# A change to a kernel

A Trainium2 kernel in Tile for eight cores. Each change is traced through the code before it is run; then its result is given, and at the end why.

## The inputs

From the reference program:

~~~python
D_MODEL = 1024
BATCH = 1
SEQ = 512
DEPTH = 1
N_META = 16
BLOCK_Q = 128
DIFF_HEADS = 8
DIFF_HEAD_DIM = 64
DIFF_V_DIM = 2 * DIFF_HEAD_DIM
DIFF_QK = DIFF_HEADS * 2 * DIFF_HEAD_DIM
DIFF_WIDTH = DIFF_HEADS * DIFF_V_DIM
SB_HEADS = 16
SB_HEAD_DIM = 64
SB_WIDTH = SB_HEADS * SB_HEAD_DIM
IN_SIZES = [DIFF_QK, DIFF_QK, DIFF_WIDTH, DIFF_WIDTH,
            SB_WIDTH, SB_WIDTH, SB_WIDTH, SB_WIDTH,
            D_MODEL, D_MODEL]
IN_OFFSETS = [int(v) for v in np.cumsum(IN_SIZES)[:-1]]
N_IN = int(sum(IN_SIZES))
DN_ALPHA = (2.0 * DEPTH) ** 0.25
DN_BETA = (8.0 * DEPTH) ** -0.25
LN_EPS = 1e-5
RMS_EPS = 1e-5
kernel_name = 'hybrid_diffattn_stickbreaking_gated_merge'
_drawn_inputs = setup_float32
def setup_float32(seed: int = 0) -> dict:
    key = jax.random.key(0)
    ks = jax.random.split(key, 14)
    f32 = jnp.float32
    x = jax.random.normal(ks[0], (BATCH, SEQ, D_MODEL), f32)
    meta_tokens = jax.random.normal(ks[1], (N_META, D_MODEL), f32)
    emb_ln_g = 1.0 + 0.02 * jax.random.normal(ks[2], (D_MODEL,), f32)
    emb_ln_b = 0.02 * jax.random.normal(ks[3], (D_MODEL,), f32)
    col_scale = np.concatenate([np.full((n,), DN_BETA if i in (2, 6) else 1.0, np.float32)
                                for i, n in enumerate(IN_SIZES)])
    w_in = jax.random.normal(ks[4], (DEPTH, D_MODEL, N_IN), f32) * (D_MODEL ** -0.5) * jnp.asarray(col_scale)
    b_gate = 0.01 * jax.random.normal(ks[5], (DEPTH, 2, D_MODEL), f32)
    diff_lambda = 0.1 * jax.random.normal(ks[6], (DEPTH, 4, DIFF_HEAD_DIM), f32)
    diff_subln_g = 1.0 + 0.02 * jax.random.normal(ks[7], (DEPTH, DIFF_V_DIM), f32)
    w_br_diff = jax.random.normal(ks[8], (DEPTH, DIFF_WIDTH, D_MODEL), f32) * (DIFF_WIDTH ** -0.5) * DN_BETA
    w_br_sb = jax.random.normal(ks[9], (DEPTH, SB_WIDTH, D_MODEL), f32) * (SB_WIDTH ** -0.5) * DN_BETA
    w_out = jax.random.normal(ks[10], (DEPTH, D_MODEL, D_MODEL), f32) * (D_MODEL ** -0.5) * DN_BETA
    ln_g = 1.0 + 0.02 * jax.random.normal(ks[11], (DEPTH, D_MODEL), f32)
    ln_b = 0.02 * jax.random.normal(ks[12], (DEPTH, D_MODEL), f32)
    return {'x': x, 'meta_tokens': meta_tokens, 'emb_ln_g': emb_ln_g, 'emb_ln_b': emb_ln_b,
            'w_in': w_in, 'b_gate': b_gate, 'diff_lambda': diff_lambda, 'diff_subln_g': diff_subln_g,
            'w_br_diff': w_br_diff, 'w_br_sb': w_br_sb, 'w_out': w_out, 'ln_g': ln_g, 'ln_b': ln_b}
def setup_float32(seed=0):
    import zlib
    import numpy as np
    out = dict(_drawn_inputs(seed))
    spreads = {}
    factors = {'meta_tokens': 4.293,
     'emb_ln_g': 2.765,
     'emb_ln_b': 2.734,
     'b_gate': 34.679,
     'diff_lambda': 5.519,
     'diff_subln_g': 34.807,
     'ln_g': 7.984,
     'ln_b': 8.168}
    for name, (base, spread) in spreads.items():
        noise = np.random.default_rng([zlib.crc32(name.encode()), seed]).standard_normal(out[name].shape)
        drawn = base * np.exp(spread * noise) if base else spread * noise
        out[name] = __import__('jax').numpy.asarray(drawn.astype(out[name].dtype))
    for name, factor in factors.items():
        out[name] = (out[name] * factor).astype(out[name].dtype)
    return out
def setup_inputs():
    return {k: jnp.asarray(v).astype(jnp.bfloat16) for k, v in setup_float32(0).items()}
~~~

## The kernel

This version passes the check below. Lines that stand in the diff are not repeated here, as marked.

~~~python
import numpy as np
import ml_dtypes
from concourse import mybir, bass
AF = mybir.ActivationFunctionType
ALU = mybir.AluOpType
bf = mybir.dt.bfloat16
f32 = mybir.dt.float32
f32r = mybir.dt.float32r
EPS = 1e-5
ALPHA = 2.0 ** 0.25
NEG = -1e30
GROUPS = [list(range(8))]
Q0 = [max(0, 128 * j - 16) for j in range(5)]
NC = [512 - q for q in Q0]
OFF = [0, 512, 912, 1184, 1328]
def input_shard_spec():
    return {}
def _consts():
    p = np.arange(128)
    ident = np.eye(128, dtype=np.float32)
    negtri = -(p[:, None] >= p[None, :]).astype(np.float32)
    c = np.arange(144)
    mask = np.where(p[:, None] < c[None, :], 0.0, NEG).astype(np.float32)
    grp = 0.125 * (p[:, None] // 8 == p[None, :] // 8).astype(np.float32)
    blob = np.concatenate([ident, negtri, mask, grp], axis=1).astype(ml_dtypes.bfloat16)
    same = (p[:, None] % 64 == p[None, :] % 64).astype(np.float32)
    sign = np.where(p < 64, 0.5, -0.5).astype(np.float32)
    fold = np.concatenate([0.5 * same, same * sign[:, None], ident], axis=1).astype(np.float32)
    slopes = 2.0 ** (-8.0 * np.arange(1, 9) / 8)
    alibi = (slopes[:, None] * np.arange(528)[None, :]).astype(np.float32)
    return blob, fold, alibi
def kernel(tc, ins, outs):
    nc = tc.nc
    out = outs[0]
    x = ins["x"]
    pid = nc.partition_id()
    blob_h, fold_h, alibi_h = _consts()
    blob_d = nc.inline_tensor(blob_h, name="cblob")
    fold_d = nc.inline_tensor(fold_h, name="cfold")
    alibi_d = nc.inline_tensor(alibi_h, name="calibi")
    import contextlib
    es = contextlib.ExitStack()
    ET = mybir.EngineType
# ... lines 44 to 51 stand in the diff
        def ptb():
            return pp.tile([128, 1024], bf, name="p")
        xt = [sb.tile([128, 1024], bf, name=f"x{j}") for j in range(4)]
# ... lines 55 to 63 stand in the diff
        nc.scalar.dma_start(out=blob[:], in_=blob_d[:, :])
        nc.scalar.dma_start(out=rows[0:8, :], in_=ins["emb_ln_g"].rearrange("(k p) -> k p", p=128))
        ident = blob[:, 0:128]
        maskneg = blob[:, 256:400]
        wv_ = ins["w_in"][0].rearrange("(k p) (b c) -> p k b c", p=128, b=10)
        wblk = {}
        def load_w(b):
            t = sb.tile([128, 8, 128], bf, name=f"w{b}")
            nc.sync.dma_start(out=t[:], in_=wv_[:, :, b, bass.ds(pid * 128, 128)])
            wblk[b] = t
        load_w(4)
        nc.sync.dma_start(out=rows[8:16, :], in_=ins["emb_ln_b"].rearrange("(k p) -> k p", p=128))
        nc.sync.dma_start(out=rows[16:17, :], in_=ins["diff_subln_g"][:, :])
        nc.sync.dma_start(out=rows[17:19, :], in_=ins["b_gate"][0, :, bass.ds(pid * 128, 128)])
        load_w(5)
        load_w(0)
        load_w(1)
        wvt = sb.tile([128, 8, 2, 128], bf, name="wvt")
        nc.sync.dma_start(out=wvt[:, :, 1, :], in_=wv_[:, :, 6, bass.ds(pid * 128, 128)])
        nc.sync.dma_start(out=wvt[:, :, 0, :], in_=wv_[:, :, 2, bass.ds(pid * 128, 128)])
        Bt = sb.tile([128, 528], f32, name="Bt")
# ... lines 85 to 101 stand in the diff
        rowg = {}
        for nm in ("emb_ln_g", "emb_ln_b", "ln_g", "ln_b"):
            rowg[nm] = sb.tile([128, 512], bf, name="r" + nm)
        for h in range(2):
            hs = slice(64 * h, 64 * h + 64)
            cs = slice(512 * h, 512 * h + 512)
            nc.sync.dma_start(out=xr[hs, :], in_=x[0, bass.ds(pid * 64, 64), cs])
# ... lines 109 to 114 stand in the diff
        mhalf = sb.tile([128, 1], f32, name="mhalf")
        m1 = sb.tile([128, 128], f32, name="m1")
        grp = sb.tile([128, 128], f32, name="grp")
        negtri = sb.tile([128, 128], f32r, name="negtri")
        negones = sb.tile([128, 128], f32r, name="negones")
        def rsqrt_pool(dst, src, n=128, neg=False):
            e = sm.tile([128, 1], f32, name="rsq")
            nc.gpsimd.tensor_scalar(e[:n], src, -1.0 if neg else 1.0, EPS, op0=ALU.mult, op1=ALU.add)
# ... lines 123 to 135 stand in the diff
                st = sm.tile([128, 2, 6], f32, name="st")
                nc.vector.bn_stats(st[:, 0, :], xt[j][:, 0:512])
                nc.vector.bn_stats(st[:, 1, :], xt[j][:, 512:1024])
                mv = sm.tile([128, 2], f32, name="mv")
                nc.vector.bn_aggr(mv[:], st[:].rearrange("p a b -> p (a b)"))
                mean[j] = mv[:, 0:1]
                rstd[j] = sm.tile([128, 1], f32, name="rs")
                rsqrt_pool(rstd[j][:], mv[:, 1:2])
            asum = {}
            def stats_act(j):
                asum[j] = sm.tile([128, 2], f32, name="as")
                nc.scalar.activation(junk[:], xt[j][:], AF.Identity, scale=1.0 / 1024, accum_out=asum[j][:, 0:1])
                nc.scalar.activation(junk[:], xt[j][:], AF.Square, scale=1.0 / 32, accum_out=asum[j][:, 1:2])
            def stats_fin(j):
                m2 = asum[j]
                nv = sm.tile([128, 1], f32, name="nv")
                nc.vector.scalar_tensor_tensor(nv[:], m2[:, 0:1], m2[:, 0:1], m2[:, 1:2], op0=ALU.mult, op1=ALU.subtract)
                mean[j] = m2[:, 0:1]
                rstd[j] = sm.tile([128, 1], f32, name="rs")
                rsqrt_pool(rstd[j][:], nv[:], neg=True)
            xh = {}
            def apply(j):
# ... lines 158 to 225 stand in the diff
                        nc.tensor.matmul(dst_ps[:, d:d + c1 - c0], lhsT=w[:, k, :], rhs=hT[:, k, c0:c1], start=(k == 0), stop=(k == 7))
            QA, QB, QF = (16, 256, 0), (256, 528, 240), (16, 528, 0)
            KA, KB, KF, KC = (0, 256, 0), (256, 512, 256), (0, 512, 0), (512, 528, 0)
# ... lines 229 to 310 stand in the diff
        sem = dict(zip(list(ex) + ["oa"], cc.sems))
        inc = {}
        def send(nm, src):
# ... lines 314 to 431 stand in the diff
            mv = sm.tile([128, 2], f32, name="fmv")
            nc.vector.bn_aggr(mv[:], st[:])
            ps = pt()
            nc.tensor.matmul(ps[:, 0:2], lhsT=fold[:, 0:128], rhs=mv[:], start=True, stop=True)
            nc.tensor.matmul(ps[:, 2:3], lhsT=fold[:, 128:256], rhs=mv[:, 0:1], start=True, stop=True)
            md = sm.tile([128, 3], f32, name="fmd")
            nc.vector.tensor_copy(md[:], ps[:, 0:3])
            vv = sm.tile([128, 1], f32, name="fvv")
            nc.vector.scalar_tensor_tensor(vv[:], md[:, 2:3], md[:, 2:3], md[:, 1:2], op0=ALU.mult, op1=ALU.add)
# ... lines 441 to 454 stand in the diff
            p = pt()
            for cb in range(4):
                for R in range(8):
                    nc.tensor.matmul(p[:, 64 * cb:64 * cb + 64], lhsT=w[:, R, 512 * half + 128 * cb:512 * half + 128 * cb + 128], rhs=YA[:, R, :],
                                     start=(R == 0), stop=(R == 7))
            return p[:, 0:256]
        recv("ys")
# ... lines 462 to 470 stand in the diff
        for half in range(2):
            p = branch(wtail["w_br_diff"], ex["yd"], half)
            nc.vector.tensor_tensor(mdm[:, half, :], p, ex["md"][:, 4 * half:4 * half + 4, :].rearrange("p a b -> p (a b)"), op=ALU.mult)
            nc.vector.tensor_tensor(mg[:, 4 * half:4 * half + 4, :].rearrange("p a b -> p (a b)"), mdm[:, half, :], ms[:, half, :], op=ALU.add)
        for k in range(8):
            for h in range(2):
                nc.tensor.matmul(po[64 * h:64 * h + 64, :], lhsT=mg[:, k, :], rhs=wtail["w_out"][:, k, 512 * h:512 * h + 512],
                                 start=False, stop=(k == 7), skip_group_check=True)
        md, rs = fold_stats(po[:])
        zg = sb.tile([128, 512], f32, name="zg")
        nc.vector.scalar_tensor_tensor(zg[:], po[:], md[:, 0:1], rowg["ln_g"][:], op0=ALU.subtract, op1=ALU.mult)
        ob = sb.tile([128, 512], bf, name="ob")
        nc.vector.scalar_tensor_tensor(ob[:], zg[:], rs[:], rowg["ln_b"][:], op0=ALU.mult, op1=ALU.add)
        n = cc.remote_dma_broadcast_einops(oa[:], ob[:], remote_sem=sem["oa"], repeat="R p f -> S p R f")
        cc.wait_inc(sem["oa"], n, acquire=[oa[:]])
        ov = out[0].rearrange("(R r) (h c) -> h r R c", r=64, h=2)
        nc.sync.dma_start(out=ov[0], in_=oa[0:64])
        nc.scalar.dma_start(out=ov[1], in_=oa[64:128])
~~~

## The check

Each version is built for the chip and then run in the instruction-level simulator with its race detector on. The run must end, and the outputs must be finite and agree with the reference within bounds. A version can fail by a data race, a semaphore race, a deadlock, NaN or inf, wrong values, a read of memory that it has not written, or a refusal by the build. The simulator fills memory that was never written with NaN and refuses most reads of bytes that still belong to an earlier tile. Tile gives a tile its slot at its first write; tiles of one tag take their slots in the order in which the code first writes them, while other ready work may be reordered; a deadlock over slots is found when the kernel is built. The race detector takes semaphore waits and drains, with what follows from them, as order. Queue order serves between TensorE's matmuls and transposes, except in the row-tile case below; on another engine it does not order a compute instruction's write after an earlier compute instruction's read, whatever the distance. It also counts as data races, when nothing orders them, two engines on one PSUM bank and 32-partition quadrant, reads included; two matmuls from different row tiles of one tiling mode into one bank and quadrant; and two Pool instructions in which different Q7 cores both read or both write the same 16 partitions, the cores being counted from each operand's start partition. A wait on an engine's compute instruction covers its earlier compute instructions. Most reads of SBUF or PSUM bytes last written under another tensor's name are refused, padding included.

## Change 1, to the kernel above

~~~diff
--- before.py
+++ after.py
@@ -44,8 +44,8 @@
     with es:
         es.enter_context(nc.allow_non_contiguous_dma(reason="column blocks"))
         sb = es.enter_context(tc.sbuf_pool(name="sb", bufs=1))
-        wk = es.enter_context(tc.sbuf_pool(name="wk", bufs=2))
-        sm = es.enter_context(tc.sbuf_pool(name="sm", bufs=6))
+        wk = es.enter_context(tc.sbuf_pool(name="wk", bufs=3))
+        sm = es.enter_context(tc.sbuf_pool(name="sm", bufs=8))
         pp = es.enter_context(tc.psum_pool(name="pp", bufs=8))
         def pt():
             return pp.tile([128, 512], f32, name="p")
@@ -55,9 +55,9 @@
         x4 = sb.tile([128, 128], bf, name="x4")
         blob = sb.tile([128, 528], bf, name="blob")
         rows = sb.tile([19, 128], bf, name="rows")
-        nc.sync.dma_start(out=xt[0][0:16, :], in_=ins["meta_tokens"][:, :])
-        nc.sync.dma_start(out=xt[0][16:128, :], in_=x[0, 0:112, :])
-        nc.scalar.dma_start(out=xt[1][:, :], in_=x[0, 112:240, :])
+        nc.sync.dma_start(out=xt[1][:, :], in_=x[0, 112:240, :])
+        nc.scalar.dma_start(out=xt[0][0:16, :], in_=ins["meta_tokens"][:, :])
+        nc.scalar.dma_start(out=xt[0][16:128, :], in_=x[0, 0:112, :])
         nc.sync.dma_start(out=xt[2][:, :], in_=x[0, 240:368, :])
         nc.scalar.dma_start(out=xt[3][:, :], in_=x[0, 368:496, :])
         nc.sync.dma_start(out=x4[:], in_=x[0, 496:512, :].rearrange("r (k p) -> (r k) p", p=128))
@@ -85,17 +85,8 @@
         nc.sync.dma_start(out=Bt[:], in_=alibi_d[bass.ds(pid, 1), :].to_broadcast([128, 528]))
         lp = sb.tile([128, 4, 64], bf, name="lp")
         nc.sync.dma_start(out=lp[:], in_=ins["diff_lambda"][0:1].to_broadcast([128, 4, 64]))
-        for b in (7, 3, 8, 9):
-            load_w(b)
-        wtail = {}
-        for nm in ("w_br_sb", "w_br_diff", "w_out"):
-            t = sb.tile([128, 8, 1024], bf, name="t" + nm)
-            wtail[nm] = t
-        def load_tail(nm):
-            src = ins[nm][0].rearrange("(k p) c -> p k c", p=128)
-            for hh in range(2):
-                nc.sync.dma_start(out=wtail[nm][:, 4 * hh:4 * hh + 4, :], in_=src[:, 4 * hh:4 * hh + 4, :])
-        load_tail("w_br_sb")
+        load_w(3)
+        load_w(7)
         fold = sb.tile([128, 384], f32, name="fold")
         nc.sync.dma_start(out=fold[:], in_=fold_d[:, :])
         xr = sb.tile([128, 512], bf, name="xr")
@@ -109,6 +100,17 @@
             for nm in rowg:
                 v = ins[nm] if len(ins[nm].shape) == 1 else ins[nm][0]
                 nc.sync.dma_start(out=rowg[nm][hs, :], in_=v[cs].partition_broadcast(64))
+        load_w(8)
+        load_w(9)
+        wtail = {}
+        for nm in ("w_br_sb", "w_br_diff", "w_out"):
+            t = sb.tile([128, 8, 1024], bf, name="t" + nm)
+            wtail[nm] = t
+        def load_tail(nm):
+            src = ins[nm][0].rearrange("(k p) c -> p k c", p=128)
+            for hh in range(2):
+                nc.sync.dma_start(out=wtail[nm][:, 4 * hh:4 * hh + 4, :], in_=src[:, 4 * hh:4 * hh + 4, :])
+        load_tail("w_br_sb")
         load_tail("w_br_diff")
         load_tail("w_out")
         hT = sb.tile([128, 8, 528], bf, name="hT")
@@ -123,13 +125,14 @@
             nc.gpsimd.tensor_tensor(dst, e[:n], mhalf[:n], op=ALU.pow)
         warm = sb.tile([128, 512], bf, name="warm")
         nc.vector.memset(warm[:], 0.0)
-        with tc.manual_schedule(engines={ET.DVE, ET.Activation, ET.Pool, ET.PE}):
+        wact = sb.tile([128, 1], bf, name="wact")
+        es.enter_context(tc.manual_schedule(engines={ET.DVE, ET.Activation, ET.Pool, ET.PE}))
+        if True:
             nc.gpsimd.memset(mhalf[:], -0.5)
             nc.gpsimd.memset(m1[:], -1.0)
             nc.gpsimd.tensor_copy(negones[:], m1[:])
+            nc.scalar.activation(wact[:], warm[:, 0:1], AF.Softplus)
             wp = pt()
-            for i in range(8):
-                nc.tensor.matmul(wp[:], lhsT=warm[:, 0:128], rhs=warm[:], start=True, stop=True)
             mean, rstd = {}, {}
             junk = sb.tile([128, 1024], bf, name="junk")
             def stats_dve(j):
@@ -158,68 +161,74 @@
                 xh[j] = sb.tile([128, 1024], bf, name=f"xh{j}")
                 nc.vector.tensor_scalar(xh[j][:], xt[j][:], mean[j], rstd[j][:], op0=ALU.subtract, op1=ALU.mult)
             tp = {}
+            BK = [(0, 0), (1, 0), (0, 1), (1, 1), (0, 2), (1, 2), (0, 3), (2, 0)]
+            def warmup(n):
+                for _ in range(n):
+                    nc.tensor.matmul(wp[:], lhsT=warm[:, 0:128], rhs=warm[:], start=True, stop=True)
             def transp(j):
                 g = j // 2
                 if g not in tp:
-                    tp[g] = (ptb(), ptb())
+                    tp[g] = (ptb(), ptb(), ptb())
                 for k in range(8):
-                    o = 256 * (k % 4) + 128 * (j % 2)
-                    nc.tensor.transpose(tp[g][k // 4][:, o:o + 128], xh[j][:, 128 * k:128 * k + 128], ident)
-            def evac(g, k, act):
-                src = tp[g][k // 4][:, 256 * (k % 4):256 * (k % 4) + 256]
+                    b, o = BK[k]
+                    o = 256 * o + 128 * (j % 2)
+                    nc.tensor.transpose(tp[g][b][:, o:o + 128], xh[j][:, 128 * k:128 * k + 128], ident)
+            def evac(g, k):
+                b, o = BK[k]
+                src = tp[g][b][:, 256 * o:256 * o + 256]
                 dst = hT[:, k, 256 * g:256 * g + 256]
-                if act:
+                if b == 1:
                     nc.scalar.activation(dst, src, AF.Identity, bias=cols[:, 8 + k:9 + k], scale=cols[:, k:k + 1])
                 else:
                     nc.vector.tensor_scalar(dst, src, cols[:, k:k + 1], cols[:, 8 + k:9 + k], op0=ALU.mult, op1=ALU.add)
-            stats_dve(0)
-            stats_act(1)
+            warmup(15)
+            stats_act(0)
+            stats_dve(1)
             stats_dve(2)
+            apply(1)
+            transp(1)
+            warmup(3)
             nc.gpsimd.tensor_copy(grp[:], blob[:, 400:528])
-            stats_fin(1)
-            apply(0)
-            transp(0)
+            stats_dve(3)
+            stats_fin(0)
+            apply(2)
+            transp(2)
+            warmup(1)
             st4 = sm.tile([128, 6], f32, name="st4")
             nc.vector.bn_stats(st4[:], x4[:])
             mv4 = sm.tile([128, 2], f32, name="mv4")
             nc.vector.bn_aggr(mv4[:], st4[:])
+            apply(0)
+            transp(0)
             nc.vector.scalar_tensor_tensor(mv4[:, 1:2], mv4[:, 0:1], mv4[:, 0:1], mv4[:, 1:2], op0=ALU.mult, op1=ALU.add)
             ps4 = pt()
             nc.tensor.matmul(ps4[:, 0:2], lhsT=grp[:], rhs=mv4[:], start=True, stop=True)
-            rowp = ptb()
-            nc.tensor.transpose(rowp[:, 0:19], rows[:, :], ident[:19, :19])
-            apply(1)
+            rowp = tp[0][2][:, 256:275]
+            nc.tensor.transpose(rowp, rows[:, :], ident[:19, :19])
             cols = sb.tile([128, 19], f32, name="cols")
-            nc.vector.tensor_copy(cols[:], rowp[:, 0:19])
-            transp(1)
-            stats_act(3)
+            nc.vector.tensor_copy(cols[:], rowp)
+            apply(3)
+            transp(3)
+            warmup(3)
+            for k in range(8):
+                evac(0, k)
             m4 = sm.tile([128, 2], f32, name="m4")
             nc.vector.tensor_copy(m4[:], ps4[:, 0:2])
             nv4 = sm.tile([128, 1], f32, name="nv4")
             nc.vector.scalar_tensor_tensor(nv4[:], m4[:, 0:1], m4[:, 0:1], m4[:, 1:2], op0=ALU.mult, op1=ALU.subtract)
             rs4 = sm.tile([128, 1], f32, name="rs4")
             rsqrt_pool(rs4[:], nv4[:], neg=True)
-            apply(2)
-            transp(2)
-            stats_fin(3)
-            for k in (0, 2):
-                evac(0, k, False)
-                evac(0, k + 1, True)
+            for k in range(8):
+                evac(1, k)
             xh4 = sb.tile([128, 128], bf, name="xh4")
             nc.vector.tensor_scalar(xh4[:], x4[:], m4[:, 0:1], rs4[:], op0=ALU.subtract, op1=ALU.mult)
-            tp4 = ptb()
-            nc.tensor.transpose(tp4[:, 0:128], xh4[:], ident)
-            apply(3)
-            transp(3)
-            for k in (4, 6):
-                evac(0, k, False)
-                evac(0, k + 1, True)
+            tp4 = tp[1][2][:, 256:384]
             t4 = sb.tile([128, 16, 8], f32, name="t4")
-            nc.vector.tensor_tensor(t4[:], tp4[:, 0:128].rearrange("p (r k) -> p r k", k=8), cols[:, 0:8].unsqueeze(1).to_broadcast([128, 16, 8]), op=ALU.mult)
-            nc.vector.tensor_tensor(hT[:, :, 512:528].rearrange("p k r -> p r k"), t4[:], cols[:, 8:16].unsqueeze(1).to_broadcast([128, 16, 8]), op=ALU.add)
+            def last_rows():
+                nc.tensor.transpose(tp4, xh4[:], ident)
+                nc.vector.tensor_tensor(t4[:], tp4.rearrange("p (r k) -> p r k", k=8), cols[:, 0:8].unsqueeze(1).to_broadcast([128, 16, 8]), op=ALU.mult)
+                nc.vector.tensor_tensor(hT[:, :, 512:528].rearrange("p k r -> p r k"), t4[:], cols[:, 8:16].unsqueeze(1).to_broadcast([128, 16, 8]), op=ALU.add)
             nc.gpsimd.tensor_copy(negtri[:], blob[:, 128:256])
-            for k in range(8):
-                evac(1, k, k % 2 == 1)
             def projT(w, pieces, dst_ps):
                 for (c0, c1, d) in pieces:
                     for k in range(8):
@@ -229,82 +238,70 @@
             pq, pk, pk2 = pt(), pt(), pt()
             projT(wblk[4], [QA], pq)
             projT(wblk[5], [KA], pk)
+            last_rows()
+            projT(wblk[5], [KB], pk)
             projT(wblk[4], [QB], pq)
-            projT(wblk[5], [KB], pk)
             projT(wblk[5], [KC], pk2)
         qs = sb.tile([128, 512], f32r, name="qs")
         ks = sb.tile([128, 640], f32r, name="ks")
-        nc.gpsimd.memset(m1[:, 0:112], 0.0)
-        nc.gpsimd.tensor_copy(ks[:, 528:640], m1[:, 0:112])
+        nc.gpsimd.tensor_scalar(ks[:, 528:640], m1[:, 0:112], 0.0, None, op0=ALU.mult)
+        nc.vector.tensor_copy(ks[:, 0:512], pk[:])
         nc.scalar.activation(qs[:], pq[:], AF.Copy, scale=0.125)
-        nc.vector.tensor_copy(ks[:, 0:512], pk[:])
         nc.vector.tensor_copy(ks[:, 512:528], pk2[:, 0:16])
-        zt = [[pt() for _ in range(2)] for _ in range(3)]
-        def zcols(j, h, c0=0, c1=None):
-            c1 = NC[j] if c1 is None else c1
-            base = OFF[j] - OFF[2] if j >= 2 else 0
-            return zt[min(j, 2)][h][:, base + c0:base + c1]
-        for js in ((2, 3, 4), (1,), (0,)):
-            for j in js:
-                for h in range(2):
-                    hs = slice(64 * h, 64 * h + 64)
-                    nc.tensor.matmul(zcols(j, h), lhsT=ks[hs, 128 * j:128 * j + 128], rhs=qs[hs, Q0[j]:512],
-                                     start=(j <= 2), stop=False, skip_group_check=True)
-            for j in js:
-                for h in range(2):
-                    if j == 0:
-                        nc.tensor.matmul(zcols(0, h, 0, 128), lhsT=ident, rhs=maskneg[:, 16:144], start=False, stop=False, skip_group_check=True)
-                    else:
-                        n = min(144, NC[j])
-                        nc.tensor.matmul(zcols(j, h, 0, n), lhsT=ident, rhs=maskneg[:, 0:n], start=False, stop=False, skip_group_check=True)
-        spt = sb.tile([128, 2, 1344], f32r, name="spt")
-        SO, SN = [0, 512, 912], [512, 400, 432]
-        for i in (2, 1, 0):
-            for h in range(2):
-                nc.scalar.activation(spt[:, h, SO[i]:SO[i] + SN[i]], zt[i][h][:, 0:SN[i]], AF.Softplus)
+        nc.gpsimd.affine_select(out=Bt[:, 384:528], in_=Bt[:, 384:528], pattern=[[-1, 144]],
+                                compare_op=ALU.is_ge, fill=NEG, base=16, channel_multiplier=1)
+        identr = sb.tile([128, 128], f32r, name="identr")
+        nc.gpsimd.tensor_copy(identr[:], ident)
         qd = sb.tile([128, 512], f32r, name="qd")
         kd = sb.tile([128, 528], f32r, name="kd")
         pq = pt()
         projT(wblk[0], [QF], pq)
         nc.vector.tensor_scalar(qd[:], pq[:], 0.125, None, op0=ALU.mult)
+        zt = [[None, None] for _ in range(3)]
+        def zcols(j, h, c0=0, c1=None):
+            c1 = NC[j] if c1 is None else c1
+            base = OFF[j] - OFF[2] if j >= 2 else 0
+            return zt[min(j, 2)][h][:, base + c0:base + c1]
+        spt = sb.tile([128, 2, 1344], f32r, name="spt")
+        aT = sb.tile([128, 2, 1344], bf, name="aT")
+        SO, SN, JS = [0, 512, 912], [512, 400, 432], [(0,), (1,), (2, 3, 4)]
+        for i in (2, 1, 0):
+            zt[i] = [pt(), pt()]
+            for j in JS[i]:
+                for h in range(2):
+                    hs = slice(64 * h, 64 * h + 64)
+                    nc.tensor.matmul(zcols(j, h), lhsT=ks[hs, 128 * j:128 * j + 128], rhs=qs[hs, Q0[j]:512],
+                                     start=(j <= 2), stop=False, skip_group_check=True)
+            for j in JS[i]:
+                for h in range(2):
+                    m = maskneg[:, 16:144] if j == 0 else maskneg[:, 0:min(144, NC[j])]
+                    nc.tensor.matmul(zcols(j, h, 0, m.shape[1]), lhsT=ident, rhs=m, start=False, stop=False, skip_group_check=True)
+            for h in range(2):
+                nc.scalar.activation(spt[:, h, SO[i]:SO[i] + SN[i]], zt[i][h][:, 0:SN[i]], AF.Softplus)
         pk = pt()
         projT(wblk[1], [KF], pk)
         nc.vector.tensor_copy(kd[:, 0:512], pk[:])
         pk2 = pt()
         projT(wblk[1], [KC], pk2)
         nc.vector.tensor_copy(kd[:, 512:528], pk2[:, 0:16])
-        for j in (4, 3, 2, 1, 0):
-            for h in range(2):
-                nc.tensor.matmul(zcols(j, h), lhsT=negtri[:], rhs=spt[:, h, OFF[j]:OFF[j] + NC[j]], start=False, stop=(j == 4), skip_group_check=True)
-                for jj in range(j + 1, 5):
+        def prefix(i):
+            mm = [(negtri, j, j) for j in JS[i]] + [(negones, j, jj) for j in JS[i] for jj in range(j + 1, 5)]
+            for n_, (w, j, jj) in enumerate(mm):
+                for h in range(2):
                     d = Q0[jj] - Q0[j]
-                    nc.tensor.matmul(zcols(j, h, d, d + NC[jj]), lhsT=negones[:], rhs=spt[:, h, OFF[jj]:OFF[jj] + NC[jj]],
-                                     start=False, stop=(jj == 4), skip_group_check=True)
-        aT = sb.tile([128, 2, 1344], bf, name="aT")
-        for i in (2, 1, 0):
+                    nc.tensor.matmul(zcols(j, h, d, d + NC[jj]), lhsT=w[:], rhs=spt[:, h, OFF[jj]:OFF[jj] + NC[jj]],
+                                     start=False, stop=(n_ == len(mm) - 1), skip_group_check=True)
             for h in range(2):
                 nc.scalar.activation(aT[:, h, SO[i]:SO[i] + SN[i]], zt[i][h][:, 0:SN[i]], AF.Exp)
         vt = sb.tile([128, 5, 256], bf, name="vt")
         vd, vs = vt[:, :, 0:128], vt[:, :, 128:256]
-        for j in range(5):
+        def values(j):
             n = 128 if j < 4 else 16
             p = pt()
             for k in range(8):
                 nc.tensor.matmul(p[:n, 0:256], lhsT=hT[:, k, 128 * j:128 * j + n], rhs=wvt[:, k, :, :].rearrange("p a b -> p (a b)"),
                                  start=(k == 0), stop=(k == 7))
             nc.vector.tensor_copy(vt[:n, j, :], p[:n, 0:256])
-        nc.gpsimd.affine_select(out=Bt[:, 384:528], in_=Bt[:, 384:528], pattern=[[-1, 144]],
-                                compare_op=ALU.is_ge, fill=NEG, base=16, channel_multiplier=1)
-        lpp = sb.tile([128, 2, 64], f32, name="lpp")
-        nc.vector.tensor_tensor(lpp[:, 0, :], lp[:, 0, :], lp[:, 1, :], op=ALU.mult)
-        nc.vector.tensor_tensor(lpp[:, 1, :], lp[:, 2, :], lp[:, 3, :], op=ALU.mult)
-        lps = sb.tile([128, 2], f32, name="lps")
-        nc.vector.reduce_sum(lps[:], lpp[:], axis=mybir.AxisListType.X)
-        lpe = sb.tile([128, 2], f32, name="lpe")
-        nc.scalar.activation(lpe[:], lps[:], AF.Exp)
-        nlam = sb.tile([128, 1], f32, name="nlam")
-        nc.vector.tensor_tensor(nlam[:], lpe[:, 1:2], lpe[:, 0:1], op=ALU.subtract)
-        nc.vector.tensor_scalar(nlam[:], nlam[:], -0.2, None, op0=ALU.add)
         ex = {nm: sb.tile([128, 8, 64], bf, name="x" + nm) for nm in ("ys", "md", "ms", "yd")}
         oa = sb.tile([128, 8, 512], bf, name="oa")
         cc = es.enter_context(tc.collective(replica_groups=GROUPS, shared_outs=[t[:] for t in ex.values()] + [oa[:]], sems=5))
@@ -314,118 +311,6 @@
             inc[nm] = cc.remote_dma_broadcast_einops(ex[nm][:], src[:].rearrange("p (s f) -> p s f", s=8), remote_sem=sem[nm], rearrange="R p S f -> S p R f")
         def recv(nm):
             cc.wait_inc(sem[nm], inc[nm], acquire=[ex[nm][:]])
-        E = {}
-        def scores(i):
-            L = 144 + 128 * i
-            qsl = slice(128 * i, 128 * i + 128)
-            lo = max(0, L - 512)
-            S = [pt(), pt()]
-            if lo:
-                S0 = [pt(), pt()]
-                for c in range(2):
-                    nc.tensor.matmul(S0[c][:, 0:16], lhsT=qd[64 * c:64 * c + 64, qsl], rhs=kd[64 * c:64 * c + 64, 0:lo], start=True, stop=True)
-            for c in range(2):
-                nc.tensor.matmul(S[c][:, 0:L - lo], lhsT=qd[64 * c:64 * c + 64, qsl], rhs=kd[64 * c:64 * c + 64, lo:L], start=True, stop=True)
-            P, dg = [], []
-            for c in range(2):
-                E = wk.tile([128, 528], f32, name=f"E{c}")
-                nm = sm.tile([128, 1], f32, name="nm")
-                init = 3.0e38
-                if lo:
-                    nm0 = sm.tile([128, 1], f32, name="nm0")
-                    nc.vector.tensor_tensor_reduce(out=E[:, 0:lo], in0=S0[c][:, 0:16], in1=Bt[:, 528 - L:528 - L + lo], scale=-1.0, scalar=init,
-                                                   op0=ALU.add, op1=ALU.min, accum_out=nm0[:])
-                    init = nm0[:]
-                nc.vector.tensor_tensor_reduce(out=E[:, lo:L], in0=S[c][:, 0:L - lo], in1=Bt[:, 528 - L + lo:528], scale=-1.0, scalar=init,
-                                               op0=ALU.add, op1=ALU.min, accum_out=nm[:])
-                Pc = wk.tile([128, 528], bf, name=f"P{c}")
-                ss = sm.tile([128, 1], f32, name="ss")
-                nc.scalar.activation(Pc[:, 0:L], E[:, 0:L], AF.Exp, bias=nm[:], scale=-1.0, accum_out=ss[:])
-                r = sm.tile([128, 1], f32, name="r")
-                nc.vector.reciprocal(r[:], ss[:])
-                d = wk.tile([128, 128], bf, name=f"dg{c}")
-                if c == 0:
-                    nc.vector.tensor_scalar(d[:], ident, r[:], None, op0=ALU.mult)
-                else:
-                    nc.vector.tensor_scalar(d[:], ident, r[:], nlam[:], op0=ALU.mult, op1=ALU.mult)
-                P.append(Pc)
-                dg.append(d)
-            return P, dg
-        YdT = sb.tile([128, 512], bf, name="YdT")
-        def softmax_out(i, P, dg, g2d):
-            qsl = slice(128 * i, 128 * i + 128)
-            nt = i + 2
-            AT = wk.tile([128, 640], bf, name="AT")
-            at = pt()
-            y = pt()
-            for j in range(nt):
-                n = 128 if j < nt - 1 else 16
-                o = at[:n, 128 * j:128 * j + 128] if j < nt - 1 else y[:n, 128:256]
-                for c in range(2):
-                    nc.tensor.matmul(o, lhsT=P[c][:, 128 * j:128 * j + n], rhs=dg[c][:], start=(c == 0), stop=(c == 1))
-            w = 128 * (nt - 1)
-            nc.vector.tensor_copy(AT[:, 0:w], at[:, 0:w])
-            nc.scalar.copy(AT[:16, w:w + 128], y[:16, 128:256])
-            for j in range(nt):
-                n = 128 if j < nt - 1 else 16
-                nc.tensor.matmul(y[:, 0:128], lhsT=AT[:n, 128 * j:128 * j + 128], rhs=vd[:n, j, :], start=(j == 0), stop=(j == nt - 1))
-            jk = wk.tile([128, 128], bf, name="jk")
-            ssq = sm.tile([128, 1], f32, name="ssq")
-            nc.scalar.activation(jk[:], y[:, 0:128], AF.Square, scale=128.0 ** -0.5, accum_out=ssq[:])
-            rr = sm.tile([128, 1], f32, name="rr")
-            rsqrt_pool(rr[:], ssq[:])
-            yn = wk.tile([128, 128], bf, name="yn")
-            nc.vector.tensor_scalar(yn[:], y[:, 0:128], rr[:], None, op0=ALU.mult)
-            yt = ptb()
-            nc.tensor.transpose(yt[:, 0:128], yn[:], ident)
-            nc.vector.tensor_tensor(YdT[:, qsl], yt[:, 0:128], g2d[:, qsl], op=ALU.mult)
-        def tanh_of(b, bias=None):
-            p = pt()
-            projT(wblk[b], [QF], p)
-            th = wk.tile([128, 512], f32, name="th")
-            if bias is None:
-                nc.scalar.activation(th[:], p[:], AF.Tanh, scale=0.5)
-            else:
-                nc.scalar.activation(th[:], p[:], AF.Tanh, bias=bias, scale=0.5)
-            return p, th
-        def silu2(b, name):
-            p, th = tanh_of(b)
-            t = sb.tile([128, 512], bf, name=name)
-            nc.vector.scalar_tensor_tensor(t[:], th[:], 1.0, p[:], op0=ALU.add, op1=ALU.mult)
-            return t
-        order = (3, 2, 1, 0)
-        sc = {}
-        sc[3] = scores(3)
-        sc[2] = scores(2)
-        g2d0 = silu2(3, "g2d0")
-        sg4 = sb.tile([128, 1], f32, name="sg4")
-        nc.vector.tensor_scalar(sg4[:], cols[:, 16:17], 0.4, None, op0=ALU.mult)
-        g2d = sb.tile([128, 512], bf, name="g2d")
-        nc.vector.tensor_scalar(g2d[:], g2d0[:], sg4[:], None, op0=ALU.mult)
-        softmax_out(3, *sc[3], g2d)
-        sc[1] = scores(1)
-        softmax_out(2, *sc[2], g2d)
-        sc[0] = scores(0)
-        softmax_out(1, *sc[1], g2d)
-        softmax_out(0, *sc[0], g2d)
-        send("yd", YdT)
-        g2s = silu2(7, "g2s")
-        yp = pt()
-        for j in range(5):
-            n = 128 if j < 4 else 16
-            for h in range(2):
-                nc.tensor.matmul(yp[64 * h:64 * h + 64, Q0[j]:512], lhsT=vs[:n, j, 64 * h:64 * h + 64],
-                                 rhs=aT[:n, h, OFF[j]:OFF[j] + NC[j]], start=(j == 0), stop=(j == 4), skip_group_check=True)
-        YsT = sb.tile([128, 512], bf, name="YsT")
-        nc.vector.scalar_tensor_tensor(YsT[:], yp[:], 0.5, g2s[:], op0=ALU.mult, op1=ALU.mult)
-        send("ys", YsT)
-        hb = sb.tile([128, 2], f32, name="hb")
-        nc.vector.tensor_scalar(hb[:], cols[:, 17:19], 0.5, None, op0=ALU.mult)
-        for t_, (nm, b) in enumerate((("md", 8), ("ms", 9))):
-            p, th = tanh_of(b, bias=hb[:, t_:t_ + 1])
-            sgm = sb.tile([128, 512], bf, name=f"sg{t_}")
-            nc.vector.tensor_scalar(sgm[:], th[:], 0.5, 0.5, op0=ALU.mult, op1=ALU.add)
-            send(nm, sgm)
         def fold_stats(src):
             st = sm.tile([128, 6], f32, name="fst")
             nc.vector.bn_stats(st[:], src)
@@ -441,14 +326,155 @@
             rs = sm.tile([128, 1], f32, name="frs")
             rsqrt_pool(rs[:], vv[:])
             return md, rs
+        Sx, Ex, nmx, Px, ssx, dgx, ATx, yx, rrx = ({} for _ in range(9))
+        def S_mm(i):
+            L = 144 + 128 * i
+            qsl = slice(128 * i, 128 * i + 128)
+            lo = max(0, L - 512)
+            S0 = [pt(), pt()] if lo else None
+            S = [pt(), pt()]
+            if lo:
+                for c in range(2):
+                    nc.tensor.matmul(S0[c][:, 0:16], lhsT=qd[64 * c:64 * c + 64, qsl], rhs=kd[64 * c:64 * c + 64, 0:lo], start=True, stop=True)
+            for c in range(2):
+                nc.tensor.matmul(S[c][:, 0:L - lo], lhsT=qd[64 * c:64 * c + 64, qsl], rhs=kd[64 * c:64 * c + 64, lo:L], start=True, stop=True)
+            for c in range(2):
+                E = wk.tile([128, 528], f32, name=f"E{c}")
+                nm = sm.tile([128, 1], f32, name="nm")
+                init = 3.0e38
+                if lo:
+                    nm0 = sm.tile([128, 1], f32, name="nm0")
+                    nc.vector.tensor_tensor_reduce(out=E[:, 0:lo], in0=S0[c][:, 0:16], in1=Bt[:, 528 - L:528 - L + lo], scale=-1.0, scalar=init,
+                                                   op0=ALU.add, op1=ALU.min, accum_out=nm0[:])
+                    init = nm0[:]
+                nc.vector.tensor_tensor_reduce(out=E[:, lo:L], in0=S[c][:, 0:L - lo], in1=Bt[:, 528 - L + lo:528], scale=-1.0, scalar=init,
+                                               op0=ALU.add, op1=ALU.min, accum_out=nm[:])
+                Px[i, c] = wk.tile([128, 528], bf, name=f"P{c}")
+                ssx[i, c] = sm.tile([128, 1], f32, name="ss")
+                nc.scalar.activation(Px[i, c][:, 0:L], E[:, 0:L], AF.Exp, bias=nm[:], scale=-1.0, accum_out=ssx[i, c][:])
+        def dg(i):
+            for c in range(2):
+                r = sm.tile([128, 1], f32, name="r")
+                nc.vector.reciprocal(r[:], ssx[i, c][:])
+                dgx[i, c] = wk.tile([128, 128], bf, name=f"dg{c}")
+                if c == 0:
+                    nc.vector.tensor_scalar(dgx[i, c][:], ident, r[:], None, op0=ALU.mult)
+                else:
+                    nc.vector.tensor_scalar(dgx[i, c][:], ident, r[:], nlam[:], op0=ALU.mult, op1=ALU.mult)
+        def C(i):
+            nt = i + 2
+            ATx[i] = AT = wk.tile([128, 640], bf, name="AT")
+            at = pt()
+            yx[i] = y = pt()
+            for j in range(nt):
+                n = 128 if j < nt - 1 else 16
+                o = at[:n, 128 * j:128 * j + 128] if j < nt - 1 else y[:n, 128:256]
+                for c in range(2):
+                    nc.tensor.matmul(o, lhsT=Px[i, c][:, 128 * j:128 * j + n], rhs=dgx[i, c][:], start=(c == 0), stop=(c == 1))
+            w = 128 * (nt - 1)
+            nc.vector.tensor_copy(AT[:, 0:w], at[:, 0:w])
+            nc.scalar.copy(AT[:16, w:w + 128], y[:16, 128:256])
+        def AV(i):
+            nt = i + 2
+            y = yx[i]
+            for j in range(nt):
+                n = 128 if j < nt - 1 else 16
+                nc.tensor.matmul(y[:, 0:128], lhsT=ATx[i][:n, 128 * j:128 * j + 128], rhs=vd[:n, j, :], start=(j == 0), stop=(j == nt - 1))
+            jk = wk.tile([128, 128], bf, name="jk")
+            ssq = sm.tile([128, 1], f32, name="ssq")
+            nc.scalar.activation(jk[:], y[:, 0:128], AF.Square, scale=128.0 ** -0.5, accum_out=ssq[:])
+            rrx[i] = sm.tile([128, 1], f32, name="rr")
+            rsqrt_pool(rrx[i][:], ssq[:])
+        YdT = sb.tile([128, 512], bf, name="YdT")
+        def T(i):
+            qsl = slice(128 * i, 128 * i + 128)
+            yn = wk.tile([128, 128], bf, name="yn")
+            nc.vector.tensor_scalar(yn[:], yx[i][:, 0:128], rrx[i][:], None, op0=ALU.mult)
+            yt = ptb()
+            nc.tensor.transpose(yt[:, 0:128], yn[:], ident)
+            nc.vector.tensor_tensor(YdT[:, qsl], yt[:, 0:128], g2d[:, qsl], op=ALU.mult)
+        def tanh_of(b, bias=None):
+            p = pt()
+            projT(wblk[b], [QF], p)
+            th = wk.tile([128, 512], f32, name="th")
+            if bias is None:
+                nc.scalar.activation(th[:], p[:], AF.Tanh, scale=0.5)
+            else:
+                nc.scalar.activation(th[:], p[:], AF.Tanh, bias=bias, scale=0.5)
+            return p, th
+        sgm = {}
+        def m_gate(t_, nm, b):
+            p, th = tanh_of(b, bias=hb[:, t_:t_ + 1])
+            sgm[nm] = sb.tile([128, 512], bf, name=f"sg{t_}")
+            nc.vector.tensor_scalar(sgm[nm][:], th[:], 0.5, 0.5, op0=ALU.mult, op1=ALU.add)
+        lpp = sb.tile([128, 2, 64], f32, name="lpp")
+        nc.vector.tensor_tensor(lpp[:, 0, :], lp[:, 0, :], lp[:, 1, :], op=ALU.mult)
+        nc.vector.tensor_tensor(lpp[:, 1, :], lp[:, 2, :], lp[:, 3, :], op=ALU.mult)
+        lps = sb.tile([128, 2], f32, name="lps")
+        nc.vector.reduce_sum(lps[:], lpp[:], axis=mybir.AxisListType.X)
+        sg4 = sb.tile([128, 1], f32, name="sg4")
+        hb = sb.tile([128, 2], f32, name="hb")
+        nc.vector.tensor_scalar(sg4[:], cols[:, 16:17], 0.4, None, op0=ALU.mult)
+        nc.vector.tensor_scalar(hb[:], cols[:, 17:19], 0.5, None, op0=ALU.mult)
+        prefix(2)
+        prefix(1)
+        values(0)
+        prefix(0)
+        lpe = sb.tile([128, 2], f32, name="lpe")
+        nc.scalar.activation(lpe[:], lps[:], AF.Exp)
+        nlam = sb.tile([128, 1], f32, name="nlam")
+        nc.vector.tensor_tensor(nlam[:], lpe[:, 1:2], lpe[:, 0:1], op=ALU.subtract)
+        nc.vector.tensor_scalar(nlam[:], nlam[:], -0.2, None, op0=ALU.add)
+        values(1)
+        values(2)
+        S_mm(3)
+        values(3)
+        S_mm(2)
+        values(4)
+        p, th = tanh_of(3)
+        g2d0 = sb.tile([128, 512], bf, name="g2d0")
+        g2d = sb.tile([128, 512], bf, name="g2d")
+        dg(3)
+        C(3)
+        nc.vector.scalar_tensor_tensor(g2d0[:], th[:], 1.0, p[:], op0=ALU.add, op1=ALU.mult)
+        nc.vector.tensor_scalar(g2d[:], g2d0[:], sg4[:], None, op0=ALU.mult)
+        dg(2)
+        S_mm(1)
+        yp = pt()
+        for j in range(5):
+            n = 128 if j < 4 else 16
+            for h in range(2):
+                nc.tensor.matmul(yp[64 * h:64 * h + 64, Q0[j]:512], lhsT=vs[:n, j, 64 * h:64 * h + 64],
+                                 rhs=aT[:n, h, OFF[j]:OFF[j] + NC[j]], start=(j == 0), stop=(j == 4), skip_group_check=True)
+        AV(3)
+        C(2)
+        p, th = tanh_of(7)
+        T(3)
+        AV(2)
+        dg(1)
+        g2s = sb.tile([128, 512], bf, name="g2s")
+        nc.vector.scalar_tensor_tensor(g2s[:], th[:], 1.0, p[:], op0=ALU.add, op1=ALU.mult)
+        YsT = sb.tile([128, 512], bf, name="YsT")
+        nc.vector.scalar_tensor_tensor(YsT[:], yp[:], 0.5, g2s[:], op0=ALU.mult, op1=ALU.mult)
+        send("ys", YsT)
+        C(1)
+        S_mm(0)
+        m_gate(0, "md", 8)
+        send("md", sgm["md"])
+        T(2)
+        AV(1)
+        dg(0)
+        C(0)
+        m_gate(1, "ms", 9)
+        send("ms", sgm["ms"])
+        T(1)
+        AV(0)
         md, rs = fold_stats(xr[:])
         hr = sb.tile([128, 512], f32, name="hr")
         hrr = sb.tile([128, 512], f32r, name="hrr")
         nc.vector.scalar_tensor_tensor(hr[:], xr[:], md[:, 0:1], rowg["emb_ln_g"][:], op0=ALU.subtract, op1=ALU.mult)
         nc.vector.scalar_tensor_tensor(hr[:], hr[:], rs[:], rowg["emb_ln_b"][:], op0=ALU.mult, op1=ALU.add)
         nc.vector.tensor_scalar(hrr[:], hr[:], ALPHA, None, op0=ALU.mult)
-        identr = sb.tile([128, 128], f32r, name="identr")
-        nc.gpsimd.tensor_copy(identr[:], ident)
         po = pt()
         nc.tensor.matmul(po[:], lhsT=identr[:], rhs=hrr[:], start=True, stop=False, skip_group_check=True)
         def branch(w, YA, half):
@@ -462,9 +488,13 @@
         recv("md")
         recv("ms")
         ms = sb.tile([128, 2, 256], bf, name="ms")
-        for half in range(2):
+        def branch_s(half):
             p = branch(wtail["w_br_sb"], ex["ys"], half)
             nc.vector.tensor_tensor(ms[:, half, :], p, ex["ms"][:, 4 * half:4 * half + 4, :].rearrange("p a b -> p (a b)"), op=ALU.mult)
+        branch_s(0)
+        T(0)
+        send("yd", YdT)
+        branch_s(1)
         recv("yd")
         mg = sb.tile([128, 8, 64], bf, name="mg")
         mdm = sb.tile([128, 2, 256], bf, name="mdm")
~~~

### Trace

1. Inventory, in diff order.
   - `wk` goes from 2 to 3 bufs and `sm` from 6 to 8; the first `xt` loads swap queues.
   - The loads of w7, w3, w8, w9 and the tail weights move among the other loads.
   - `wact` and a Softplus on it are added. `manual_schedule` now stays open to the end through `es`.
   - The transposes use three banks per pair through `BK`. `rowp` and `tp4` become columns of `tp[0][2]` and `tp[1][2]`. `last_rows` is new.
   - The zero tail of `ks` becomes a Pool `tensor_scalar`; `affine_select` and `identr` move up.
   - `zt` is allocated per group; `prefix(i)` and `values(j)` become functions.
   - Scores and outputs split into `S_mm`, `dg`, `C`, `AV`, `T`. The sends are reordered to ys, md, ms, yd.

2. SBUF space, in bytes per partition.
   - One `wk` set: E 2·2112, P 2·1056, dg 2·256, AT 1280, jk and yn 512, th 2048, together 10688. Three sets make 32064.
   - `sm`: 22 names at 32 bytes, `st` at 64, makes 736; times 8 is 5888.
   - `sb`: x, x4, blob, rows 9760; w 16384; wvt 4096; Bt and lp 2624; tails 49152; fold, xr, rowg 6656; hT 8448; m1, grp, negtri, negones 2048; warm, junk, xh 11264; xh4, t4 768; qs, ks, qd, kd 8768; spt 10752; aT 5376; vt 2560; ex, oa 12288; lpp 512; YdT, YsT, g2d0, g2d, g2s, two sg 7168; hr, hrr 4096; identr 512; ms, mg, mdm 3072; zg, ob 3072; small columns about 320. That is about 169700.
   - Total about 207650 against about 208 KiB, the usable size the Trainium skill's SBUF page gives. It fits with about 5 KB left.

3. PSUM slots at the front. All tiles share tag `p` with 8 slots, so under program order a ninth first write needs an earlier release. `wp` takes 1; `transp(1)` writes `tp[0]` banks 0, 1, 2 (slots 2–4); `transp(2)` takes 5–7; `ps4` takes 8. Does `rowp` need a ninth? No, it is `tp[0][2][:, 256:275]`. Next is `pq`: the last `warmup(3)` precedes it and `wp` has no reader, so a slot is free. `pk` and `pk2` follow all `evac` calls and the `m4` copy. Only `tp[1][2]` is still live, for `tp4`. No cycle.

4. `BK` layout. k = 0,2,4,6 go to bank 0 offsets 0–3, k = 1,3,5 to bank 1 offsets 0–2, k = 7 to bank 2 offset 0. Each slice is 256 bf16; four fill exactly 2048 bytes. `rowp` and `tp4` begin at column 256, past k = 7. Could an odd 19-column transpose damage something? It can zero column 275, which nothing reads. Do ACT and DVE share a bank? `if b == 1` sends bank 1 alone to ACT; banks 0 and 2 go to DVE. `tp4` is written after `evac(1, 7)` reads its bank, in the same tile, so the dependency is tracked.

5. Order of the front under strict queues. Pool: rsqrt of 1, 2, `grp`, rsqrt of 3, 0, then 4. DVE: stats 1 and 2, `apply(1)`, stats 3, `stats_fin(0)`, `apply(2)`, x4 stats, `apply(0)`, `mv4`, `cols`, `apply(3)`, evacs. PE: `transp(1)`, `transp(2)`, `transp(0)`, `ps4`, `rowp`, `transp(3)`. Each consumer stands after its producer in code order, so no queue waits on its own later entry. `cols` is assigned before the first `evac` call, so the closure is bound. All 19 rows are loaded before the transpose reads them.

6. `last_rows` and the projections. QA reads hT 16:256 and KA 0:256. Does QB, reading up to 528, see the last rows? `last_rows()` precedes `projT(wblk[4], [QB], pq)`, so yes. QB's `start` clears the bits of pq's bank, but QA is complete and its data stays; QB writes disjoint columns 240:512. The same holds for KB in `pk`.

7. `ks[:, 528:640]` becomes m1 · 0 = -0.0. `m1` was memset to -1.0 over 128 columns and is never rewritten now. This is SBUF to SBUF on Pool, legal. `ks` is then written at 0:512, 512:528 and 528:640, complete before `128*j` reaches 640.

8. Score banks. After `qd` is read from `pq`, `zt` takes six slots; `pk` and `pk2` make eight and are freed by the `kd` copies. Then `values(0)` has room. Are the two row tiles h = 0, 1 put in one bank? `zcols(j, h)` uses `zt[..][h]`, separate tiles. For group 2, j = 2 starts, and j = 3, 4 write other columns with clear bits, so they overwrite. Masks: j = 0 gets 128 columns, j = 1 gets 144, j = 4 gets 16.

9. `prefix`. For i = 2 the list is negtri 2, 3, 4 and negones (2,3), (2,4), (3,4). For (3,4), d = 128 and NC[4] = 16, giving 128:144, inside NC[3] = 144. For i = 1: negtri and jj = 2, 3, 4. For i = 0: negtri and jj = 1..4. These are the old terms. All of `spt` is written before `prefix(2)`, and Exp follows each group. `stop` lands on the last item for both h.

10. Slots from `S_mm(3)` on. It takes S0 ×2 and S ×2, all released by its own DVE reductions. `tanh_of(3)` holds p across `C(3)`, whose `y` stays until `T(3)`. Peak near `tanh_of(7)`: yx3, yx2, yp, p, four tiles; `T(3)` adds one. Later: `po`, yx0, a branch tile and `yt`. It never nears eight.

11. Rotating SBUF tags. P: items 3, 2, 1 are live at most, and `C(3)` precedes `S_mm(1)`; `S_mm(0)` comes after `C(1)`. AT: `AV(3)` precedes `C(2)`, and `AV(2)` precedes `C(1)`. `ss`: at most six of eight. `th`: each is consumed before two more appear. No slot waits for a later instruction.

12. Names and values. `p, th` of `tanh_of(3)` are used before `tanh_of(7)` rebinds them; `p` inside `values` and `m_gate` is local. `nlam` is written before `dg(3)`, `g2d` before `T(3)`, `hb` before `m_gate`, `vt` in full before `AV(3)`. In `C`, `y[:16,128:256]` is copied out before AV's `start` in that bank. AV clears bits only, and the reader is tracked.

13. Collectives. Could in-order queues make `recv` wait for a send behind it? `recv("ys")`, `recv("md")`, `recv("ms")` follow all three sends. `T(0)` needs `rrx[0]`, whose Pool rsqrt is in `AV(0)`, before those receives. `send("yd")` stands before `recv("yd")`. Each has its own entry in `sem`, so no increment is shared. Even if waits sit on Pool, no cycle appears.

14. Weighing. No printed line shows an unordered access, an unwritten read or a slot cycle. The riskiest new access is `tp4` reusing the bank of `evac(1, 7)`; it closes because it is the same tile, in disjoint columns, with the evacuation earlier in the code. SBUF fits. What remains open is how the builder treats the collective inside the wider manual schedule, which no printed line faults. The forecast is a pass.

Verdict before the run: it passes the check (chance of passing: 80 in 100).

### Result

The version passed the check.

## Why change 1 passed

A near version deadlocked:

~~~text
concourse.bass_interp.DeadlockException: Deadlock detected!
Tile p_296 (needed by I-297, InstMatmult from kernel.py::207) is waiting for a slot of tag 'p' (without tag= or offset=, a tile's tag is its name) of pool 'pp' (bufs=8); all of that tag's slots are held by p_195, p_235, p_236, p_237, p_267, p_268, p_269, p_294.
If the tiles on a line above must be live at the same time, raise bufs= for their tag or give some of them another tag.
Core 0, ins I-299, InstTensorCopy from kernel.py::209 deadlocked waiting for instruction I-297, InstMatmult from kernel.py::207 to complete in instruction I-299
[cut]
~~~

From that version to this one:

~~~diff
--- before.py
+++ after.py
@@ -204,8 +204,8 @@
             ps4 = pt()
             nc.tensor.matmul(ps4[:, 0:2], lhsT=grp[:], rhs=mv4[:], start=True, stop=True)
-            rowp = ptb()
-            nc.tensor.transpose(rowp[:, 0:19], rows[:, :], ident[:19, :19])
+            rowp = tp[0][2][:, 256:275]
+            nc.tensor.transpose(rowp, rows[:, :], ident[:19, :19])
             cols = sb.tile([128, 19], f32, name="cols")
-            nc.vector.tensor_copy(cols[:], rowp[:, 0:19])
+            nc.vector.tensor_copy(cols[:], rowp)
             apply(3)
             transp(3)
@@ -223,9 +223,9 @@
             xh4 = sb.tile([128, 128], bf, name="xh4")
             nc.vector.tensor_scalar(xh4[:], x4[:], m4[:, 0:1], rs4[:], op0=ALU.subtract, op1=ALU.mult)
-            tp4 = ptb()
+            tp4 = tp[1][2][:, 256:384]
             t4 = sb.tile([128, 16, 8], f32, name="t4")
             def last_rows():
-                nc.tensor.transpose(tp4[:, 0:128], xh4[:], ident)
-                nc.vector.tensor_tensor(t4[:], tp4[:, 0:128].rearrange("p (r k) -> p r k", k=8), cols[:, 0:8].unsqueeze(1).to_broadcast([128, 16, 8]), op=ALU.mult)
+                nc.tensor.transpose(tp4, xh4[:], ident)
+                nc.vector.tensor_tensor(t4[:], tp4.rearrange("p (r k) -> p r k", k=8), cols[:, 0:8].unsqueeze(1).to_broadcast([128, 16, 8]), op=ALU.mult)
                 nc.vector.tensor_tensor(hT[:, :, 512:528].rearrange("p k r -> p r k"), t4[:], cols[:, 8:16].unsqueeze(1).to_broadcast([128, 16, 8]), op=ALU.add)
             nc.gpsimd.tensor_copy(negtri[:], blob[:, 128:256])
~~~

The tightest place is the PSUM tag `p`, which `pt()` and `ptb()` share; the message gives it eight slots. By the `ps4` matmul all eight are held:
- `wp` holds one.
- `tp[0]` holds three banks, first written by `transp(1)`.
- `tp[1]` holds three, first written by `transp(2)`.
- `ps4` holds one.

None can be released yet. `wp` is written again by the `warmup(3)` after `transp(3)`, behind the row transpose in the scheduled TensorE order. The `tp` banks wait for `evac`, which needs `cols`. `ps4` is read by the `m4` copy, which stands after the first evacuations.

The passing line is `rowp = tp[0][2][:, 256:275]`: no ninth tile, and columns past the 256 that k = 7 uses.

The near version had `rowp = ptb()`. Its message matches: p_296, needed by matmult I-297, waits while eight tiles hold every slot, and copy I-299 waits for I-297. By the order of first writes the holders are `wp`, six `tp` banks and `ps4`; I-297 is the row transpose and I-299 the copy into `cols`. The slot limit comes from the message, the order from the code. The `tp4` change also saves a tile, but the message does not involve it: its first write follows the evacuations.

On a chip. No chip run of this version is shown, and a pass in the simulator leaves that open.

The trace in hindsight. Step 3 decided it: it counted `wp`, three, three and `ps4` as eight slots, asked whether `rowp` needs a ninth, and closed that with the quoted slice. It did not spell out why none of the eight could be released by then; the near run shows that. Step 14 named `tp4` as the riskiest access, while the run points to `rowp`. No step's conclusion proves false here; in step 2 the 22 `sm` names include `st`, so 21 stand at 32 bytes, and the total 736 is right. The pass settles for the simulator the open doubt about the collective inside the wider manual schedule. Step 13's hedge about waits on Pool is not needed: `cc.wait_inc` by default executes nothing and holds no engine. Step 2's sum, about 207650 bytes of about 208 KiB, comes only from printed tiles; the build accepted the space.

To carry over. When a change gives a manually ordered front more PSUM tiles of one tag, count the tiles already written whose last use comes later in that order, at each new first write. A small result can take spare columns of a bank already held, if the tile's other columns stay untouched and no accumulation is still open in that bank.
